# A change to a kernel

A Trainium2 kernel in Tile for eight cores. Each change is traced through the code before it is run; then its result is given, and at the end why.

## The inputs

From the reference program:

~~~python
D_MODEL = 1024
BATCH = 1
SEQ = 1024
DEPTH = 2
N_MIXERS = 2
EXPAND = 2
D_INNER = EXPAND * D_MODEL
CONF_KERNEL = 31
HEADDIM = 64
SSD_HEADS = D_INNER // HEADDIM
SSD_GROUPS = 4
D_STATE = 128
SSD_CONV = 5
CHUNK = 128
SSD_CONV_DIM = D_INNER + 2 * SSD_GROUPS * D_STATE
SSD_IN = D_INNER + SSD_CONV_DIM + 2 * SSD_HEADS
N_CONF_LAYERS = (DEPTH + 1) // 2
N_SSD_LAYERS = DEPTH // 2
EPS = 1e-5
kernel_name = "bidir_conformer_ssd_hybrid"
_drawn_inputs = setup_float32
def setup_float32(seed: int = 0) -> dict:
    key = jax.random.key(0)
    ks = jax.random.split(key, 20)
    f32 = jnp.float32
    NC, NS = N_CONF_LAYERS, N_SSD_LAYERS
    x = jax.random.normal(ks[0], (BATCH, SEQ, D_MODEL), f32)
    norm_w = 1.0 + 0.02 * jax.random.normal(ks[1], (DEPTH, D_MODEL), f32)
    final_norm_w = 1.0 + 0.02 * jax.random.normal(ks[2], (D_MODEL,), f32)
    cm_w_in = jax.random.normal(ks[3], (NC, D_MODEL, 3 * D_INNER), f32) * D_MODEL ** -0.5
    cm_dw_w = jax.random.normal(ks[4], (NC, CONF_KERNEL, D_INNER), f32) * CONF_KERNEL ** -0.5
    cm_dw_b = 0.02 * jax.random.normal(ks[5], (NC, D_INNER), f32)
    cm_ln_w = 1.0 + 0.02 * jax.random.normal(ks[6], (NC, D_INNER), f32)
    cm_ln_b = 0.02 * jax.random.normal(ks[7], (NC, D_INNER), f32)
    cm_w_out = jax.random.normal(ks[8], (NC, D_INNER, D_MODEL), f32) * D_INNER ** -0.5
    ssd_w_in = jax.random.normal(ks[9], (NS, D_MODEL, SSD_IN), f32) * D_MODEL ** -0.5
    ssd_conv_w = jax.random.normal(ks[10], (NS, SSD_CONV, SSD_CONV_DIM), f32) * SSD_CONV ** -0.5
    ssd_conv_b = 0.02 * jax.random.normal(ks[11], (NS, SSD_CONV_DIM), f32)
    u = jax.random.uniform(ks[12], (NS, 2, SSD_HEADS), f32)
    dt0 = jnp.exp(u * (math.log(0.1) - math.log(0.001)) + math.log(0.001))
    ssd_dt_bias = dt0 + jnp.log(-jnp.expm1(-dt0))
    ssd_A_log = jnp.log(jax.random.uniform(ks[13], (NS, 2, SSD_HEADS), f32, 1.0, 16.0))
    ssd_D = 1.0 + 0.1 * jax.random.normal(ks[14], (NS, SSD_HEADS), f32)
    ssd_norm_w = 1.0 + 0.02 * jax.random.normal(ks[15], (NS, D_INNER), f32)
    ssd_w_out = jax.random.normal(ks[16], (NS, D_INNER, D_MODEL), f32) * D_INNER ** -0.5
    return {"x": x, "norm_w": norm_w, "final_norm_w": final_norm_w,
            "cm_w_in": cm_w_in, "cm_dw_w": cm_dw_w, "cm_dw_b": cm_dw_b,
            "cm_ln_w": cm_ln_w, "cm_ln_b": cm_ln_b, "cm_w_out": cm_w_out,
            "ssd_w_in": ssd_w_in, "ssd_conv_w": ssd_conv_w, "ssd_conv_b": ssd_conv_b,
            "ssd_dt_bias": ssd_dt_bias, "ssd_A_log": ssd_A_log, "ssd_D": ssd_D,
            "ssd_norm_w": ssd_norm_w, "ssd_w_out": ssd_w_out}
def setup_float32(seed=0):
    import zlib
    import numpy as np
    out = dict(_drawn_inputs(seed))
    spreads = {}
    factors = {'final_norm_w': 2.783,
     'cm_dw_b': 3.303,
     'cm_ln_w': 5.369,
     'cm_ln_b': 6.457,
     'ssd_conv_b': 2.683,
     'ssd_norm_w': 3.952}
    for name, (base, spread) in spreads.items():
        noise = np.random.default_rng([zlib.crc32(name.encode()), seed]).standard_normal(out[name].shape)
        drawn = base * np.exp(spread * noise) if base else spread * noise
        out[name] = __import__('jax').numpy.asarray(drawn.astype(out[name].dtype))
    for name, factor in factors.items():
        out[name] = (out[name] * factor).astype(out[name].dtype)
    return out
def setup_inputs():
    return {k: jnp.asarray(v).astype(jnp.bfloat16) for k, v in setup_float32(0).items()}
~~~

## The kernel

This version passes the check below. Parts that the changes do not touch are left out, as marked.

~~~python
from contextlib import ExitStack
import concourse.bass as bass
from concourse import mybir
from concourse.replica_groups import PhysicalAddress, get_dma_mask_from_physical, logical_to_physical_core_id
BF = mybir.dt.bfloat16
F32 = mybir.dt.float32
ACT = mybir.ActivationFunctionType
ALU = mybir.AluOpType
ENG = mybir.EngineType
G = [list(range(8))]
EPS = 1e-5
def input_shard_spec():
    return {}
def kernel(tc, ins, outs):
    nc = tc.nc
    x = ins["x"][0]
    out = outs[0][0]
    sdma = nc.sync.dma_start
    gdma = nc.gpsimd.dma_start
    with (
        tc.sbuf_pool(name="const", bufs=1) as cp,
        tc.sbuf_pool(name="big", bufs=1) as bp,
        tc.sbuf_pool(name="work", bufs=2) as wp,
        tc.psum_pool(name="psum", bufs=1) as pp,
        tc.tile_pool(name="dram", bufs=1, space=bass.MemoryType.DRAM) as dp,
        ExitStack() as order,
    ):
        def k4(name, shape):
            return bp.tile(shape, BF, name=name, tag="k4", bufs=7)
        def k2(name, shape):
            return bp.tile(shape, BF, name=name, tag="k2", bufs=10)
        def k8(name, shape):
            return bp.tile(shape, BF, name=name, tag="k8", bufs=4)
        def ps_mm(name="mm"):
            return pp.tile([128, 512], F32, name=name, tag="mm", bufs=4)
        def ps_acc(name="acc"):
            return pp.tile([128, 512], F32, name=name, tag="acc", bufs=2)
        def ps_tp(name="tp"):
            return pp.tile([128, 1024], BF, name=name, tag="tp", bufs=2)
        man = {ENG.SP, ENG.PE, ENG.Activation, ENG.Pool}
        order.enter_context(tc.manual_schedule(engines=man | {ENG.DVE}))
        xt = [k4(f"xt{i}", [128, 2, 1024]) for i in range(4)]
        for i in range(2):
            sdma(out=xt[i][:], in_=x[i * 256:(i + 1) * 256, :].rearrange("(a p) d -> p a d", p=128))
# ... lines 45 to 47 left out
        win = ins["cm_w_in"][0].rearrange("(k p) n -> p k n", p=128)
        wv = [k4(f"w1_{j}", [128, 8, 256]) for j in range(3)]
        for j in range(2):
            sdma(out=wv[j][:], in_=win[:, :, bass.ds(pid * 256 + 2048 * j, 256)])
        for i in range(2, 4):
            sdma(out=xt[i][:], in_=x[i * 256:(i + 1) * 256, :].rearrange("(a p) d -> p a d", p=128))
        sdma(out=wv[2][:], in_=win[:, :, bass.ds(pid * 256 + 4096, 256)])
        dww = cp.tile([32, 256], BF, name="dww")
        nc.vector.memset(dww[:], 0.0)
        sdma(out=dww[0:31, :], in_=ins["cm_dw_w"][0][:, bass.ds(pid * 256, 256)])
        vec = cp.tile([38, 128], BF, name="vec")
        cbias = ins["ssd_conv_b"][0]
        cw = ins["ssd_conv_w"][0]
        rows = lambda v: v.rearrange("(k p) -> k p", p=128)
        sdma(out=vec[0:16, :], in_=rows(ins["cm_ln_w"][0]))
        sdma(out=vec[16:18, :], in_=rows(ins["ssd_norm_w"][0][bass.ds(pid * 256, 256)]))
        sdma(out=vec[18:20, :], in_=rows(ins["cm_dw_b"][0][bass.ds(pid * 256, 256)]))
        sdma(out=vec[20:21, :], in_=rows(cbias[bass.ds(grp * 128 + odd * 512 + 2048, 128)]))
        for b in range(2):
            sdma(out=vec[21 + 5 * b:26 + 5 * b, :], in_=cw[:, bass.ds(pid * 256 + 128 * b, 128)])
        sdma(out=vec[31:36, :], in_=cw[:, bass.ds(grp * 128 + odd * 512 + 2048, 128)])
        sdma(out=vec[36:38, :], in_=rows(cbias[bass.ds(pid * 256, 256)]))
        rowb = cp.tile([128, 5, 4], BF, name="rowb")
        sdma(out=rowb[:, 0:2, :], in_=ins["ssd_dt_bias"][0][:, bass.ds(pid * 4, 4)].partition_broadcast(128))
        sdma(out=rowb[:, 2:4, :], in_=ins["ssd_A_log"][0][:, bass.ds(pid * 4, 4)].partition_broadcast(128))
        sdma(out=rowb[:, 4, :], in_=ins["ssd_D"][0, bass.ds(pid * 4, 4)].partition_broadcast(128))
        warm = cp.tile([128, 512], BF, name="warm")
        nc.vector.memset(warm[:], 0.5)
        def keep_warm(n):
            ps = pp.tile([128, 512], F32, name="wps", tag="tp", bufs=2)
            for _ in range(n):
                nc.tensor.matmul(ps[:], lhsT=warm[:, 0:128], rhs=warm[:], start=True, stop=True)
        keep_warm(15)
        onesf = cp.tile([128, 128], F32, name="onesf")
        nc.gpsimd.memset(onesf[:], 1.0)
        identf = cp.tile([128, 128], F32, name="identf")
        nc.gpsimd.affine_select(out=identf[:], in_=onesf[:], compare_op=ALU.is_equal, fill=0.0, base=0,
                                pattern=[[-1, 128]], channel_multiplier=1)
        ident = cp.tile([128, 128], BF, name="ident")
        nc.vector.tensor_copy(out=ident[:], in_=identf[:])
        mhalf = cp.tile([128, 8], F32, name="mhalf")
        nc.gpsimd.memset(mhalf[:], -0.5)
        vecn = cp.tile([16, 128], BF, name="vecn")
        gdma(out=vecn[:], in_=ins["norm_w"].rearrange("l (k p) -> (l k) p", p=128))
        onemean = cp.tile([128, 1], BF, name="onemean")
        nc.vector.memset(onemean[:], 1.0 / 2048)
# ... lines 94 to 96 left out
        nc.vector.tensor_tensor(out=hid[:], in0=ident[:, 0:32], in1=ident[:, 32:64], op=ALU.add)
        nc.vector.tensor_tensor(out=hid[:], in0=hid[:], in1=ident[:, 64:96], op=ALU.add)
        nc.vector.tensor_tensor(out=hid[:], in0=hid[:], in1=ident[:, 96:128], op=ALU.add)
# ... lines 100 to 102 left out
        dgx = k2("dgx", [128, 8, 128])
        hnT = [k8(f"hnT{h}", [128, 8, 512]) for h in range(2)]
        def sq_x(i):
            nc.scalar.activation(out=junk[:], in_=xt[i][:, 0, :], func=ACT.Square, accum_out=ss[:, 2 * i:2 * i + 1])
            nc.vector.scalar_tensor_tensor(out=h1[:], in0=xt[i][:, 1, :], scalar=1.0, in1=xt[i][:, 1, :], op0=ALU.mult, op1=ALU.mult,
                                           accum_out=ss[:, 2 * i + 1:2 * i + 2])
        def fin_x(i):
            sl = slice(2 * i, 2 * i + 2)
            nc.vector.tensor_scalar(out=rs[:, sl], in0=ss[:, sl], scalar1=1.0 / 1024, scalar2=EPS, op0=ALU.mult, op1=ALU.add)
            nc.gpsimd.tensor_tensor(out=rs[:, sl], in0=rs[:, sl], in1=mhalf[:, 0:2], op=ALU.pow)
        def dg_x(i):
            for t in (2 * i, 2 * i + 1):
                nc.vector.tensor_scalar(out=dgx[:, t, :], in0=ident[:], scalar1=rs[:, t:t + 1], scalar2=None, op0=ALU.mult)
        junk = wp.tile([128, 1024], BF, name="junk", tag="junk", bufs=1)
        h1 = bp.tile([128, 1024], F32, name="h1")
        def xpose(half):
            for k in range(8):
                ps = ps_mm("tx")
                for t in range(4):
                    i = 4 * half + t
                    nc.tensor.matmul(ps[:, t * 128:(t + 1) * 128], lhsT=xt[i // 2][:, i % 2, k * 128:(k + 1) * 128],
                                     rhs=dgx[:, i, :], start=True, stop=True)
                if k % 2 == 0:
                    nc.vector.tensor_scalar(out=hnT[half][:, k, :], in0=ps[:], scalar1=vn[:, k:k + 1], scalar2=None, op0=ALU.mult)
                else:
                    nc.scalar.activation(out=hnT[half][:, k, :], in_=ps[:], func=ACT.Copy, scale=vn[:, k:k + 1])
        def proj(w, cb, half):
            ps = ps_mm()
            for k in range(8):
                nc.tensor.matmul(ps[:], lhsT=w[:, k, cb * 128:(cb + 1) * 128], rhs=hnT[half][:, k, :], start=(k == 0), stop=(k == 7))
            return ps
        upad = []
        for cb in range(2):
            u = k2(f"upad{cb}", [128, 1056])
            nc.vector.memset(u[:, 0:15], 0.0)
            nc.vector.memset(u[:, 1039:1056], 0.0)
            upad.append(u)
        def glu(cb, half, between=None):
            pv = proj(wv[0], cb, half)
            if between:
                between()
            pg = proj(wv[1], cb, half)
            th = wp.tile([128, 512], BF, name="th", tag="th")
            nc.scalar.activation(out=th[:], in_=pg[:], func=ACT.Tanh, scale=0.5)
            nc.vector.scalar_tensor_tensor(out=upad[cb][:, 15 + half * 512:15 + half * 512 + 512], in0=th[:], scalar=1.0,
                                           in1=pv[:], op0=ALU.add, op1=ALU.mult)
# ... lines 149 to 155 left out
        nc.tensor.transpose(vps[:, 0:16], vecn[:], ident[0:16, 0:16])
        vn = cp.tile([128, 16], F32, name="vn")
        nc.vector.tensor_copy(out=vn[:], in_=vps[:, 0:16])
# ... lines 159 to 166 left out
        nc.gpsimd.affine_select(out=trile[:], in_=onesf[:], compare_op=ALU.is_ge, fill=0.0, base=0,
                                pattern=[[1, 128]], channel_multiplier=-1)
        trige = cp.tile([128, 128], F32, name="trige")
        nc.gpsimd.affine_select(out=trige[:], in_=onesf[:], compare_op=ALU.is_ge, fill=0.0, base=0,
# ... lines 171 to 175 left out
        nc.gpsimd.tensor_scalar(out=lsel[:], in0=mask2[:], scalar1=-1.0, scalar2=1.0, op0=ALU.mult, op1=ALU.add)
        glu(0, 0)
        glu(1, 0, between=lambda: xpose(1))
        vps = ps_tp("vps")
        nc.tensor.transpose(vps[:, 0:38], vec[:], ident[0:38, 0:38])
        vc = cp.tile([128, 38], F32, name="vc")
        nc.vector.tensor_copy(out=vc[:], in_=vps[:, 0:38])
        snw = vc[:, 16:18]
        dps = ps_tp("dps")
        for cb in range(2):
            nc.tensor.transpose(dps[:, cb * 32:(cb + 1) * 32], dww[:, cb * 128:(cb + 1) * 128], ident[0:32, 0:32])
        dwT = cp.tile([128, 2, 32], BF, name="dwT")
        nc.vector.tensor_copy(out=dwT[:], in_=dps[:, 0:64].rearrange("p (a b) -> p a b", a=2))
        dwst = cp.tile([128, 2, 4, 8], BF, name="dwst")
        for cb in range(2):
            for q in range(4):
                for cg in range(4):
                    nc.gpsimd.tensor_copy(out=dwst[32 * q:32 * q + 32, cb, cg, :], in_=dwT[32 * cg:32 * cg + 32, cb, 8 * q:8 * q + 8])
        wd = bp.tile([128, 2, 32, 32], BF, name="wd", tag="k5", bufs=1)
        for cb in range(2):
            nc.gpsimd.tensor_tensor(
                out=wd[:, cb],
                in0=dwst[:, cb].rearrange("p g i -> p (g i)").unsqueeze(2).broadcast_to([128, 32, 32]),
# ... lines 199 to 235 stand in the diff
        ur = [k2(f"ur{cb}", [128, 8, 128]) for cb in range(2)]
        dgw = k4("dgw", [128, 16, 128])
        for i in range(16):
            nc.vector.tensor_scalar(out=dgw[:, i, :], in0=ident[:], scalar1=vc[:, i:i + 1], scalar2=None, op0=ALU.mult)
        def zproj(cb, half):
            pz = proj(wv[2], cb, half)
            nc.scalar.activation(out=zs[cb][:, half * 4:half * 4 + 4, :], in_=pz[:].rearrange("p (s t) -> p s t", s=4), func=ACT.Silu)
        def conv31(cb):
            for half in range(2):
                ps = ps_acc("cv")
                for i in range(8):
                    for cg in range(4):
                        nc.tensor.matmul(ps[32 * cg:32 * cg + 32, :], lhsT=wd[:, cb, cg * 8 + i, :],
                                         rhs=usts[cb][:, cg, half * 512 + i:half * 512 + i + 512],
                                         start=(i == 0), stop=(i == 7), tile_position=(0, 32 * cg))
                nc.scalar.activation(out=us[cb][:, half * 4:half * 4 + 4, :], in_=ps[:].rearrange("p (s t) -> p s t", s=4),
                                     func=ACT.Identity, bias=vc[:, 18 + cb:19 + cb])
        zproj(0, 0)
        zproj(0, 1)
# ... lines 255 to 303 stand in the diff
        rstd = cp.tile([128, 128], BF, name="rstd")
        nc.vector.tensor_copy(out=rstd[:], in_=sb2[:, 0:128])
        mrp = ps_tp("mrp")
        nc.tensor.transpose(mrp[:, 0:128], mrc[:], ident[:])
        mrow = cp.tile([128, 128], BF, name="mrow")
# ... lines 309 to 314 stand in the diff
            nc.vector.tensor_tensor(out=yt[:], in0=ur[cb][:, sl, :], in1=rstd[:].unsqueeze(1).broadcast_to([128, 4, 128]), op=ALU.mult)
            ps = ps_mm("ln")
            for j in range(4):
                s = 2 * (4 * q + j) + cb
                reg = ps[:, j * 128:(j + 1) * 128]
                nc.tensor.matmul(reg, lhsT=dgw[:, s, :], rhs=yt[:, j, :], start=True, stop=False)
                nc.tensor.matmul(reg, lhsT=lnr[:, s * 128:(s + 1) * 128], rhs=mrow[:], start=False, stop=True)
            sg = wp.tile([128, 4, 128], BF, name="sg", tag="sg")
            nc.scalar.activation(out=sg[:], in_=ps[:].rearrange("p (a b) -> p a b", a=4), func=ACT.Silu)
            nc.vector.tensor_tensor(out=gT[:, cb, sl, :], in0=sg[:], in1=zr[cb][:, sl, :], op=ALU.mult)
# ... lines 325 to 372 stand in the diff
                col = 21 + 5 * b + t
                nc.vector.tensor_scalar(out=dg[:, b, t, :], in0=ident[:], scalar1=vc[:, col:col + 1], scalar2=None, op0=ALU.mult)
        DI = bp.tile([128, 4, 128], BF, name="DI")
        for h in range(4):
            nc.vector.tensor_scalar(out=DI[:, h, :], in0=ident[:], scalar1=rowf[:, 16 + h:17 + h], scalar2=None, op0=ALU.mult)
        zg = k4("zg", [128, 8, 256])
        rawx = k4("rawx", [128, 2, 1028])
        rawb = k2("rawb", [128, 1028])
        for b in range(2):
            nc.vector.memset(rawx[:, b, 0:2], 0.0)
            nc.vector.memset(rawx[:, b, 1026:1028], 0.0)
        nc.vector.memset(rawb[:, 0:2], 0.0)
        nc.vector.memset(rawb[:, 1026:1028], 0.0)
# ... lines 386 to 409 stand in the diff
            for t in range(4):
                dr = wp.tile([128, 128], BF, name="dr", tag="dr", bufs=4)
                nc.vector.tensor_scalar(out=dr[:], in0=ident[:], scalar1=rsall[:, 4 * half + t, :], scalar2=None, op0=ALU.mult)
# ... lines 413 to 426 stand in the diff
        av = cp.tile([128, 64], F32, name="av")
        def v4(t):
            return t[:].rearrange("p (d c j) -> p d c j", d=2, c=8)
        nc.scalar.activation(out=dtv[:], in_=dt2, func=ACT.Softplus)
        for d in range(2):
            nc.vector.tensor_tensor(out=v4(av)[:, d], in0=v4(dtv)[:, d], in1=arow[:, 4 * d:4 * d + 4].unsqueeze(1).broadcast_to([128, 8, 4]), op=ALU.mult)
        av16 = cp.tile([128, 64], BF, name="av16")
        nc.vector.tensor_copy(out=av16[:], in_=av[:])
        corder = (3, 4, 2, 5, 1, 6, 0, 7)
        def rgen(c, d, eng):
            o = 32 * d + 4 * c
# ... lines 438 to 450 stand in the diff
        pf = ps_mm("pf")
        for d in range(2):
            nc.tensor.matmul(pf[:, 32 * d:32 * d + 32], lhsT=(trile if d == 0 else trige)[:], rhs=av[:, 32 * d:32 * d + 32], start=True, stop=True)
        pt = ps_mm("pt")
        nc.tensor.matmul(pt[:, 0:64], lhsT=onesf[:], rhs=av[:], start=True, stop=True)
        Fc = cp.tile([128, 64], F32, name="Fc")
        nc.vector.tensor_copy(out=Fc[:], in_=pf[:, 0:64])
        wst = cp.tile([128, 64], F32, name="wst")
        nc.vector.tensor_tensor(out=wst[:], in0=pt[:, 0:64], in1=Fc[:], op=ALU.subtract)
        nc.scalar.activation(out=wst[:], in_=wst[:], func=ACT.Exp)
        nc.vector.tensor_tensor(out=wst[:], in0=wst[:], in1=dtv[:], op=ALU.mult)
        dec = cp.tile([128, 64], F32, name="dec")
        nc.scalar.activation(out=dec[:], in_=pt[:, 0:64], func=ACT.Exp)
        expF = cp.tile([128, 64], F32, name="expF")
        nc.scalar.activation(out=expF[:], in_=Fc[:], func=ACT.Exp)
        Es, Xd = {}, {}
        def expo(c):
            pD = ps_mm("pD")
# ... lines 469 to 471 left out
            nc.scalar.activation(out=E[:], in_=pD[:], func=ACT.Exp)
# ... lines 473 to 475 left out
        bown = k2("bown", [128, 1024])
        for half in range(2):
            ps = ps_acc("cv5")
            for t in range(5):
                nc.tensor.matmul(ps[:], lhsT=dg[:, 2, t, :], rhs=rawb[:, half * 512 + t:half * 512 + t + 512], start=(t == 0), stop=(t == 4))
            if half == 0:
                for c in corder[:4]:
                    expo(c)
            nc.scalar.activation(out=bown[:, half * 512:(half + 1) * 512], in_=ps[:], func=ACT.Silu, bias=vc[:, 20:21])
        late = bp.tile([128, 12, 1024], BF, name="late", tag="k32", bufs=1)
        bcT = k4("bcT", [128, 2, 1024])
# ... lines 487 to 490 left out
        with tc.collective(replica_groups=G, shared_outs=[bcT[:]], sems=1, alternate_barrier_sems=True) as cc:
            for arm in tc.SwitchCoreId([ENG.Pool], n=128):
                for to in (arm.logical ^ 1, int(arm.logical)):
                    phys = logical_to_physical_core_id(to, arm.node_id_4)
                    pa = PhysicalAddress.from_phys(phys, node_id=arm.node_id_4)
                    cc.remote_dma(bcT[:, arm.logical % 2, :], bown[:], remote_sem=cc.sems[0], pid=pa.pnc, routing_id=pa.rid,
                                  dma_engine_mask=get_dma_mask_from_physical(arm.pa.phys, phys))
            cc.wait_inc(cc.sems[0], 32, acquire=[bcT[:]])
# ... lines 499 to 501 left out
        xch = k4("xch", [128, 2, 1024])
        def convx(b, half):
            ps = ps_acc("cv5x")
            for t in range(5):
                nc.tensor.matmul(ps[:], lhsT=dg[:, b, t, :], rhs=rawx[:, b, half * 512 + t:half * 512 + t + 512], start=(t == 0), stop=(t == 4))
            nc.scalar.activation(out=xch[:, b, half * 512:(half + 1) * 512], in_=ps[:], func=ACT.Silu, bias=vc[:, 36 + b:37 + b])
# ... lines 508 to 510 left out
        xtm = k4("xtm", [128, 8, 256])
        btm = k2("btm", [128, 8, 128])
        cbs = k4("cbs", [128, 8, 2, 128])
        xw = [k4(f"xw{d}", [128, 8, 4, 64]) for d in range(2)]
        def cbmm(half):
            pcb = pp.tile([128, 512], F32, name="pcb", tag="tp", bufs=2)
            for i in range(4):
                cs = slice((4 * half + i) * 128, (4 * half + i + 1) * 128)
                nc.tensor.matmul(pcb[:, i * 128:(i + 1) * 128], lhsT=bcT[:, 0, cs], rhs=bcT[:, 1, cs], start=True, stop=True)
            nc.vector.tensor_tensor(out=cbs[:, 4 * half:4 * half + 4], in0=pcb[:].rearrange("p (a t) -> p a t", a=4).unsqueeze(2).broadcast_to([128, 4, 2, 128]),
                                    in1=mask2[:].unsqueeze(1).broadcast_to([128, 4, 2, 128]), op=ALU.mult)
        def mmul(c):
            nc.vector.tensor_tensor(out=Mall[:, c], in0=Es[c][:].rearrange("p (h t) -> p h t", h=4).unsqueeze(1).broadcast_to([128, 2, 4, 128]),
                                    in1=cbs[:, c].unsqueeze(2).broadcast_to([128, 2, 4, 128]), op=ALU.mult)
        def xdtm(c):
            xd = Xd[c] = wp.tile([128, 2, 4, 64], BF, name="xd", tag="xd", bufs=4)
            nc.gpsimd.tensor_tensor(out=xd[:], in0=xtm[:, c, :].rearrange("p (h e) -> p h e", h=4).unsqueeze(1).broadcast_to([128, 2, 4, 64]),
                                    in1=v4(dtv)[:, :, c, :].unsqueeze(3).broadcast_to([128, 2, 4, 64]), op=ALU.mult)
        def xtr(half):
            tpx = pp.tile([128, 1024], BF, name="tpx", tag="mm", bufs=4)
            for i in range(4):
                c = 4 * half + i
                for b in range(2):
                    o = i * 256 + b * 128
                    nc.tensor.transpose(tpx[:, o:o + 128], xch[:, b, c * 128:(c + 1) * 128], ident[:])
            nc.vector.tensor_copy(out=xtm[:, 4 * half:4 * half + 4, :], in_=tpx[:].rearrange("p (c f) -> p c f", c=4))
        def xw_fwd(lo, hi):
            nc.vector.tensor_tensor(out=xw[0][:, lo:hi].rearrange("p c h e -> p (c h) e"), in0=xtm[:, lo:hi, :].rearrange("p c (h e) -> p (c h) e", h=4),
                                    in1=wst[:, 4 * lo:4 * hi].unsqueeze(2).broadcast_to([128, 4 * (hi - lo), 64]), op=ALU.mult)
        def xw_bwd_hi(lo, hi):
            nc.vector.tensor_tensor(out=xw[1][:, lo:hi].rearrange("p c h e -> p (c h) e"), in0=xtm[:, lo:hi, :].rearrange("p c (h e) -> p (c h) e", h=4),
                                    in1=wst[:, 32 + 4 * lo:32 + 4 * hi].unsqueeze(2).broadcast_to([128, 4 * (hi - lo), 64]), op=ALU.mult)
        def xw_bwd(c):
            o = 32 + 4 * c
            nc.gpsimd.tensor_tensor(out=xw[1][:, c], in0=xtm[:, c, :].rearrange("p (h e) -> p h e", h=4),
                                    in1=wst[:, o:o + 4].unsqueeze(2).broadcast_to([128, 4, 64]), op=ALU.mult)
        sbw = [bp.tile([128, 256], BF, name=f"sbw{i}", tag="sbw", bufs=3) for i in range(7)]
# ... lines 548 to 551 left out
        def state(step):
            Sps[step] = ps_mm("sS") if step < 4 else pp.tile([128, 512], F32, name="sS", tag="tp", bufs=2)
            smm(step, 0, Sps[step])
        def state_b(step):
            ps = pp.tile([128, 512], F32, name="sT", tag="tp", bufs=2)
            smm(step, 1, ps)
            dst = Hin[:, 6, 1, :] if step == 0 else sbw[step][:]
            nc.scalar.activation(out=dst, in_=ps[:, 0:256], func=ACT.Copy)
        Dh = {}
        def chain(step, d):
# ... lines 562 to 571 left out
            eng.tensor_tensor(out=dh[:].rearrange("p (h e) -> p h e", h=4), in0=Hin[:, c, d, :].rearrange("p (h e) -> p h e", h=4),
                              in1=dec[:, o:o + 4].unsqueeze(2).broadcast_to([128, 4, 64]), op=ALU.mult)
            if d == 1:
                chain2(step, d)
        def chain2(step, d):
            eng = nc.vector if d == 0 else nc.gpsimd
            cn = step + 1 if d == 0 else 6 - step
            eng.tensor_tensor(out=Hin[:, cn, d, :], in0=Dh[step, d][:], in1=Sps[step][:, 0:256] if d == 0 else sbw[step][:], op=ALU.add)
        ysd = k4("ysd", [128, 8, 2, 128])
        ysum = cp.tile([128, 8], F32, name="ysum")
        Ops, Y2, YG = {}, {}, {}
        SEQ = """X5 B1 T2 T3 f2 i4 S0 S1 S2 S3 H0 h1 B2 g7 k1 h2 B3 X3 E1 k2 h3 W3
               O3 E6 Y3 k3 M1 X2 T4 S4 B4 h4
               O4 D3 E0 W2 Y4 k4 M6 Z3 T5 S5 B5 h5
# ... lines 586 to 592 left out
        def outp(c):
            cs = slice(c * 128, (c + 1) * 128)
            pyo = ps_mm("pyo")
# ... lines 596 to 598 left out
        def yoff(c):
            yo = Y2[c] = wp.tile([128, 2, 4, 64], BF, name="yo", tag="yo")
            nc.vector.tensor_tensor(out=yo[:], in0=Ops[c][0][:].rearrange("p (d h e) -> p d h e", d=2, h=4),
                                    in1=v4(expF)[:, :, c, :].unsqueeze(3).broadcast_to([128, 2, 4, 64]), op=ALU.mult)
        def ydiag(c):
            pyd = Ops[c][1]
            for h in range(4):
                hs_ = slice(h * 64, (h + 1) * 64)
# ... lines 607 to 609 left out
                for d in range(2):
                    nc.tensor.matmul(pyd[:, hs_], lhsT=ident[:], rhs=Y2[c][:, d, h, :], start=False, stop=(d == 1))
# ... lines 612 to 614 left out
        def ytr(c):
            yg = YG[c]
            jk = wp.tile([128, 256], BF, name="jk", tag="jk", bufs=1)
            nc.scalar.activation(out=jk[:], in_=yg[:], func=ACT.Square, accum_out=ysum[:, c:c + 1])
            pyt = ps_tp("pyt")
            for b in range(2):
                nc.tensor.transpose(pyt[:, b * 128:(b + 1) * 128], yg[:, b * 128:(b + 1) * 128], ident[:])
            for b in range(2):
                nc.scalar.activation(out=ysd[:, c, b, :], in_=pyt[:, b * 128:(b + 1) * 128], func=ACT.Copy, scale=snw[:, b:b + 1])
        order.close()
        order.enter_context(tc.manual_schedule(engines=man | {ENG.DVE}))
        tpb = ps_tp("tpb")
        for c in range(8):
            nc.tensor.transpose(tpb[:, c * 128:(c + 1) * 128], bcT[:, 0, c * 128:(c + 1) * 128], ident[:])
# ... lines 629 to 644 left out
        ops = {"S": state, "T": state_b, "E": expo, "X": xdtm, "M": mmul, "O": outp, "Y": yoff, "D": ydiag, "Z": yfin, "F": ytr, "W": xw_bwd,
# ... lines 646 to 648 left out
        yr = k4("yr", [128, 8, 2, 128])
        ysr = cp.tile([128, 8], F32, name="ysr")
        with tc.collective(replica_groups=G, shared_outs=[yr[:], ysr[:]], sems=2) as cc:
            n0 = cc.remote_dma_broadcast_einops(yr[:], ysd[:], remote_sem=cc.sems[0], rearrange="R p S c t -> S p R c t")
            n1 = cc.remote_dma_broadcast_einops(ysr[:].unsqueeze(2), ysum[:].unsqueeze(2), remote_sem=cc.sems[1], rearrange="R p S t -> S p R t")
            cc.wait_inc(cc.sems[0], n0, acquire=[yr[:]])
            cc.wait_inc(cc.sems[1], n1, acquire=[ysr[:]])
        keep_warm(14)
        yrf = yr[:].rearrange("p r c t -> p (r c) t")
        po = [ps_acc(f"pq{n}") for n in range(2)]
        for n in range(2):
            for s in range(16):
                nc.tensor.matmul(po[n][:], lhsT=yrf[:, s, :], rhs=wo2[:, s, n * 512:(n + 1) * 512], start=(s == 0), stop=(s == 15))
        t2 = cp.tile([128, 4], F32, name="t2")
        nc.vector.reduce_sum(out=t2[:, 0:1], in_=ysr[:], axis=mybir.AxisListType.X)
        nc.vector.tensor_scalar(out=t2[:, 0:1], in0=t2[:, 0:1], scalar1=1.0 / 2048, scalar2=EPS, op0=ALU.mult, op1=ALU.add)
        nc.gpsimd.tensor_tensor(out=t2[:, 1:2], in0=t2[:, 0:1], in1=mhalf[:, 0:1], op=ALU.pow)
        sq3 = cp.tile([128, 2], F32, name="sq3")
        hw = bp.tile([128, 512], F32, name="hw", tag="k2", bufs=10)
        ob = k2("ob", [128, 1024])
        for n in range(2):
            ns = slice(n * 512, (n + 1) * 512)
            nc.vector.scalar_tensor_tensor(out=h1[:, ns], in0=po[n][:], scalar=t2[:, 1:2], in1=h1[:, ns], op0=ALU.mult, op1=ALU.add)
            nc.scalar.activation(out=junk[:, 0:512], in_=h1[:, ns], func=ACT.Square, accum_out=sq3[:, n:n + 1])
            if n == 0:
                nc.gpsimd.tensor_tensor(out=hw[:], in0=h1[:, ns], in1=fnw[:, ns], op=ALU.mult)
        nc.vector.tensor_tensor(out=t2[:, 2:3], in0=sq3[:, 0:1], in1=sq3[:, 1:2], op=ALU.add)
        nc.vector.tensor_scalar(out=t2[:, 2:3], in0=t2[:, 2:3], scalar1=1.0 / 1024, scalar2=EPS, op0=ALU.mult, op1=ALU.add)
        nc.gpsimd.tensor_tensor(out=t2[:, 3:4], in0=t2[:, 2:3], in1=mhalf[:, 0:1], op=ALU.pow)
        nc.vector.scalar_tensor_tensor(out=ob[:, 512:1024], in0=h1[:, 512:1024], scalar=t2[:, 3:4], in1=fnw[:, 512:1024], op0=ALU.mult, op1=ALU.mult)
# ... lines 679 to 681 left out
        sdma(out=out[0:128, :], in_=ob[:])
        with tc.collective(replica_groups=G, shared_outs=[oa, oc[0], oc[1]], sems=3) as cc:
            for step in range(3):
                for arm in tc.SwitchCoreId([ENG.Pool], n=128):
# ... lines 686 to 689 left out
                    dest = dict(remote_sem=cc.sems[step], pid=to.pnc, routing_id=to.rid, dma_engine_mask=masks[me])
                    mine = range(1, 4) if step == 0 else range(4, 8)
                    if me == 0:
                        if step == 0:
                            cc.wait_entry_barrier(synchronizes=[oa])
                        cc.wait_inc(cc.sems[step], sum(masks[r].bit_count() for r in mine), acquire=[oa if step == 0 else oc[step - 1]])
                    elif me in mine:
                        if step == 0:
                            cc.remote_dma(oa[:, me - 1, :], ob[:], **dest)
                        else:
                            cc.remote_dma(oc[step - 1][:, me - 4, :], ob[:, (step - 1) * 512:step * 512], **dest)
                    elif step == 0:
                        cc.wait_entry_barrier(synchronizes=[oa])
                if step == 0:
                    sdma(out=out[128:512, :].rearrange("(r p) f -> p r f", p=128), in_=oa)
                else:
                    sdma(out=out[512:1024, (step - 1) * 512:step * 512].rearrange("(r p) f -> p r f", p=128), in_=oc[step - 1])
~~~

## The check

Each version is built for the chip and then run in the instruction-level simulator with its race detector on. The run must end, and the outputs must be finite and agree with the reference within bounds. A version can fail by a data race, a semaphore race, a deadlock, NaN or inf, wrong values, a read of memory that it has not written, or a refusal by the build. The simulator fills memory that was never written with NaN and refuses most reads of bytes that still belong to an earlier tile. Tile gives a tile its slot at its first write; tiles of one tag take their slots in the order in which the code first writes them, while other ready work may be reordered; a deadlock over slots is found when the kernel is built.

## Change 1, to the kernel above

~~~diff
--- before.py
+++ after.py
@@ -199,37 +199,52 @@
                 in1=hid[:].unsqueeze(1).broadcast_to([128, 32, 32]), op=ALU.mult)
         wo1 = bp.tile([128, 16, 1024], BF, name="wo1", tag="k32", bufs=1)
         wo1src = ins["cm_w_out"][0].rearrange("(k p) n -> p k n", p=128)
-        usts = []
-        def shift(cb):
-            ust = k8(f"ust{cb}", [128, 4, 1032])
-            ud = dp.tile([128, 1056], BF, name=f"ud{cb}")
-            sdma(out=ud[:], in_=upad[cb][:])
+        usts = [k8(f"ust{cb}", [128, 4, 1032]) for cb in range(2)]
+        uds = [[dp.tile([128, w], BF, name=f"ud{cb}{i}") for i, w in enumerate((527, 529))] for cb in range(2)]
+        def bounce(cb, part):
+            sdma(out=uds[cb][part][:], in_=upad[cb][:, 527 * part:527 + 529 * part])
+        def spread(cb, part):
             for q in range(4):
-                sdma(out=ust[32 * q:32 * q + 32, :, :], in_=ud[:, 8 * q:8 * q + 1032].rearrange("(g c) t -> c g t", c=32))
-            usts.append(ust)
-        glu(0, 1)
+                e = 527 - 8 * q
+                dst, src = (usts[cb][32 * q:32 * q + 32, :, 0:e], uds[cb][0][:, 8 * q:527]) if part == 0 else (
+                    usts[cb][32 * q:32 * q + 32, :, e:1032], uds[cb][1][:, 0:1032 - e])
+                sdma(out=dst, in_=src.rearrange("(g c) t -> c g t", c=32))
+        def wo1_load(c):
+            sdma(out=wo1[:, 4 * c:4 * c + 4, :], in_=wo1src[:, 4 * c:4 * c + 4, :])
         xown = bp.tile([128, 1024], BF, name="xown")
         sdma(out=xown[:], in_=x[bass.ds(pid * 128, 128), :])
-        for c in range(4):
-            sdma(out=wo1[:, 4 * c:4 * c + 4, :], in_=wo1src[:, 4 * c:4 * c + 4, :])
-        shift(0)
         win2 = ins["ssd_w_in"][0].rearrange("(k p) n -> p k n", p=128)
         wbc = bp.tile([128, 8, 128], BF, name="wbc")
+        wx = bp.tile([128, 8, 256], BF, name="wx")
+        wzd = bp.tile([128, 8, 264], BF, name="wzd")
+        lnr = k4("lnr", [128, 2048])
+        wo1_load(0)
+        bounce(0, 0)
+        wo1_load(1)
+        spread(0, 0)
+        bounce(1, 0)
         sdma(out=wbc[:], in_=win2[:, :, bass.ds(grp * 128 + odd * 512 + 4096, 128)])
-        wx = bp.tile([128, 8, 256], BF, name="wx")
+        spread(1, 0)
+        glu(0, 1)
+        bounce(0, 1)
         sdma(out=wx[:], in_=win2[:, :, bass.ds(pid * 256 + 2048, 256)])
-        lnr = k4("lnr", [128, 2048])
+        spread(0, 1)
         nc.vector.memset(lnr[:], 0.0)
         glu(1, 1)
-        shift(1)
-        wzd = bp.tile([128, 8, 264], BF, name="wzd")
+        bounce(1, 1)
         sdma(out=wzd[:, :, 0:256], in_=win2[:, :, bass.ds(pid * 256, 256)])
+        spread(1, 1)
+        wo1_load(2)
+        wo1_load(3)
+        sdma(out=lnr[0:1, :], in_=ins["cm_ln_w"][:, :])
+        sdma(out=lnr[1:2, :], in_=ins["cm_ln_b"][:, :])
         for d in range(2):
             sdma(out=wzd[:, :, 256 + 4 * d:260 + 4 * d], in_=win2[:, :, bass.ds(pid * 4 + (5120 + 32 * d), 4)])
-        sdma(out=lnr[0:1, :], in_=ins["cm_ln_w"][:, :])
-        sdma(out=lnr[1:2, :], in_=ins["cm_ln_b"][:, :])
-        order.close()
-        order.enter_context(tc.manual_schedule(engines=man))
+        rowf = cp.tile([128, 20], F32, name="rowf")
+        nc.vector.tensor_copy(out=rowf[:], in_=rowb[:].rearrange("p a b -> p (a b)"))
+        arow = cp.tile([128, 8], F32, name="arow")
+        nc.scalar.activation(out=arow[:], in_=rowf[:, 8:16], func=ACT.Exp)
+        nc.vector.tensor_scalar(out=arow[:], in0=arow[:], scalar1=-1.0, scalar2=None, op0=ALU.mult)
         zs = [k2(f"zs{cb}", [128, 8, 128]) for cb in range(2)]
         us = [k2(f"us{cb}", [128, 8, 128]) for cb in range(2)]
         zr = [k2(f"zr{cb}", [128, 8, 128]) for cb in range(2)]
@@ -255,49 +270,40 @@
         zproj(1, 0)
         conv31(0)
         conv31(1)
+        usq = [k2(f"usq{cb}", [128, 8, 128]) for cb in range(2)]
+        stl = cp.tile([128, 8, 4], F32, name="stl")
+        str_ = cp.tile([128, 8, 4], F32, name="str_")
+        epsr = cp.tile([128, 8, 4], F32, name="epsr")
+        nc.vector.memset(epsr[:], 0.0)
+        nc.vector.memset(epsr[:].rearrange("p s (c k) -> p (s c) k", k=2)[:, :, 1:2], EPS / 16)
+        mrc = cp.tile([128, 128], BF, name="mrc")
+        nc.vector.memset(mrc[:], 0.0)
+        nc.vector.memset(mrc[:, 1:2], 1.0)
+        mps = ps_mm("mps")
+        for cb in range(2):
+            for half in range(2):
+                sl = slice(4 * half, 4 * half + 4)
+                nc.vector.tensor_tensor(out=usq[cb][:, sl, :], in0=us[cb][:, sl, :], in1=us[cb][:, sl, :], op=ALU.mult)
+        for cb in range(2):
+            for j in range(8):
+                for kind, src in enumerate((us, usq)):
+                    o = 4 * j + 2 * cb + kind
+                    nc.tensor.matmul(mps[:, o:o + 1], lhsT=src[cb][:, j, :], rhs=onemean[:], start=True, stop=True)
+        nc.vector.tensor_tensor(out=stl[:], in0=mps[:, 0:32].rearrange("p (s t) -> p s t", t=4), in1=epsr[:], op=ALU.add)
         zproj(1, 1)
-        keep_warm(4)
-        rowf = cp.tile([128, 20], F32, name="rowf")
-        nc.vector.tensor_copy(out=rowf[:], in_=rowb[:].rearrange("p a b -> p (a b)"))
-        arow = cp.tile([128, 8], F32, name="arow")
-        dum = cp.tile([128, 1], F32, name="dum")
-        nc.scalar.activation(out=arow[:], in_=rowf[:, 8:16], func=ACT.Exp)
-        nc.vector.tensor_scalar(out=arow[:], in0=arow[:], scalar1=-1.0, scalar2=None, op0=ALU.mult)
-        nc.scalar.activation(out=dum[:], in_=onesf[:, 0:1], func=ACT.Silu)
-        with tc.collective(replica_groups=G, shared_outs=[t[:] for t in zr + ur], sems=4) as cc:
-            parts = [(zr[0], zs[0]), (ur[0], us[0]), (ur[1], us[1]), (zr[1], zs[1])]
+        keep_warm(8)
+        with tc.collective(replica_groups=G, shared_outs=[t[:] for t in zr + ur] + [str_[:]], sems=5) as cc:
+            parts = [(zr[0], zs[0]), (ur[0], us[0]), (ur[1], us[1]), (str_, stl), (zr[1], zs[1])]
             incs = [cc.remote_dma_broadcast_einops(r[:], m[:], remote_sem=cc.sems[i], rearrange="R p S t -> S p R t") for i, (r, m) in enumerate(parts)]
             for i, (r, m) in enumerate(parts):
                 cc.wait_inc(cc.sems[i], incs[i], acquire=[r[:]])
-        wo2 = bp.tile([128, 16, 1024], BF, name="wo2")
-        nc.vector.tensor_copy(out=wo2[:, :, 0:1], in_=ur[1][:, 0, 0:16].unsqueeze(2))
-        wo2src = ins["ssd_w_out"][0].rearrange("(k p) n -> p k n", p=128)
-        for c in range(4):
-            sdma(out=wo2[:, 4 * c:4 * c + 4, :], in_=wo2src[:, 4 * c:4 * c + 4, :])
-        fnw = bp.tile([128, 1024], BF, name="fnw")
-        sdma(out=fnw[:], in_=ins["final_norm_w"][:].partition_broadcast(128))
-        st = ps_mm("st")
-        usq = [k2(f"usq{cb}", [128, 8, 128]) for cb in range(2)]
-        for cb in range(2):
-            nc.vector.tensor_tensor(out=usq[cb][:], in0=ur[cb][:], in1=ur[cb][:], op=ALU.mult)
-        for cb in range(2):
-            for j in range(8):
-                nc.tensor.matmul(st[:, 0:1], lhsT=ur[cb][:, j, :], rhs=onemean[:], start=(cb == 0 and j == 0), stop=(cb == 1 and j == 7))
-        st2 = ps_mm("st2")
-        for cb in range(2):
-            for j in range(8):
-                nc.tensor.matmul(st2[:, 0:1], lhsT=usq[cb][:, j, :], rhs=onemean[:], start=(cb == 0 and j == 0), stop=(cb == 1 and j == 7))
         lst = cp.tile([128, 4], F32, name="lst")
-        nc.vector.tensor_copy(out=lst[:, 0:1], in_=st[:, 0:1])
-        nc.vector.tensor_tensor(out=lst[:, 2:3], in0=lst[:, 0:1], in1=lst[:, 0:1], op=ALU.mult)
-        nc.vector.tensor_tensor(out=lst[:, 2:3], in0=st2[:, 0:1], in1=lst[:, 2:3], op=ALU.subtract)
-        nc.vector.tensor_scalar(out=lst[:, 2:3], in0=lst[:, 2:3], scalar1=0.0, scalar2=EPS, op0=ALU.max, op1=ALU.add)
+        nc.vector.reduce_sum(out=lst[:, 0:2], in_=str_[:].rearrange("p r (c k) -> p k (r c)", k=2), axis=mybir.AxisListType.X)
+        nc.vector.scalar_tensor_tensor(out=lst[:, 2:3], in0=lst[:, 0:1], scalar=lst[:, 0:1], in1=lst[:, 1:2], op0=ALU.mult, op1=ALU.subtract)
+        nc.vector.tensor_scalar(out=lst[:, 2:3], in0=lst[:, 2:3], scalar1=-1.0, scalar2=EPS, op0=ALU.mult, op1=ALU.max)
         nc.gpsimd.tensor_tensor(out=lst[:, 3:4], in0=lst[:, 2:3], in1=mhalf[:, 0:1], op=ALU.pow)
         dgl = cp.tile([128, 128], BF, name="dgl")
         nc.vector.tensor_scalar(out=dgl[:], in0=ident[:], scalar1=lst[:, 3:4], scalar2=None, op0=ALU.mult)
-        mrc = cp.tile([128, 128], BF, name="mrc")
-        nc.vector.memset(mrc[:], 0.0)
-        nc.vector.memset(mrc[:, 1:2], 1.0)
         nc.vector.scalar_tensor_tensor(out=mrc[:, 0:1], in0=lst[:, 0:1], scalar=-1.0, in1=lst[:, 3:4], op0=ALU.mult, op1=ALU.mult)
         sb2 = ps_mm("sb2")
         nc.tensor.matmul(sb2[:, 0:128], lhsT=onesb[:], rhs=dgl[:], start=True, stop=True)
@@ -309,6 +315,7 @@
         nc.scalar.activation(out=mrow[:], in_=mrp[:, 0:128], func=ACT.Copy)
         gT = k4("gT", [128, 2, 8, 128])
         po = [ps_acc(f"po{n}") for n in range(2)]
+        keep_warm(4)
         def ln_mm(cb, q):
             sl = slice(4 * q, 4 * q + 4)
             yt = wp.tile([128, 4, 128], BF, name="yt", tag="yt")
@@ -325,48 +332,54 @@
         for cb in range(2):
             for q in range(2):
                 ln_mm(cb, q)
+        po += [ps_mm(f"po{n}") for n in range(2, 4)]
         def wo_mm(n, i):
             cb, r = i // 8, i % 8
-            nc.tensor.matmul(po[n][:], lhsT=gT[:, cb, r, :], rhs=wo1[:, 2 * r + cb, n * 512:(n + 1) * 512], start=(i == 0), stop=(i == 15))
+            nc.tensor.matmul(po[n][:, 0:256], lhsT=gT[:, cb, r, :], rhs=wo1[:, 2 * r + cb, n * 256:(n + 1) * 256], start=(i == 0), stop=(i == 15))
         h1b = k2("h1b", [128, 1024])
-        hs = [k2(f"hs{n}", [128, 4, 128]) for n in range(2)]
-        sq = cp.tile([128, 2], F32, name="sq")
+        hs = [k2(f"hs{n}", [128, 2, 2, 128]) for n in range(2)]
+        sq = cp.tile([128, 4], F32, name="sq")
         def h1_out(n):
-            ns = slice(n * 512, (n + 1) * 512)
-            nc.vector.tensor_tensor(out=h1b[:, ns], in0=po[n][:], in1=xown[:, ns], op=ALU.add)
-            nc.vector.tensor_tensor(out=h1[:, ns], in0=po[n][:], in1=xown[:, ns], op=ALU.add)
-            nc.scalar.activation(out=junk[:, 0:512], in_=h1[:, ns], func=ACT.Square, accum_out=sq[:, n:n + 1])
+            ns = slice(n * 256, (n + 1) * 256)
+            nc.vector.tensor_tensor(out=h1b[:, ns], in0=po[n][:, 0:256], in1=xown[:, ns], op=ALU.add)
+            nc.vector.tensor_tensor(out=h1[:, ns], in0=po[n][:, 0:256], in1=xown[:, ns], op=ALU.add)
+            nc.scalar.activation(out=junk[:, 0:256], in_=h1[:, ns], func=ACT.Square, accum_out=sq[:, n:n + 1])
         def h1_t(n):
             tp = ps_tp("tph")
-            for k in range(4):
-                nc.tensor.transpose(tp[:, k * 128:(k + 1) * 128], h1b[:, (4 * n + k) * 128:(4 * n + k + 1) * 128], ident[:])
-            nc.vector.tensor_tensor(out=hs[n][:], in0=tp[:, 0:512].rearrange("p (k t) -> p k t", k=4),
-                                    in1=vn[:, 8 + 4 * n:12 + 4 * n].unsqueeze(2).broadcast_to([128, 4, 128]), op=ALU.mult)
-        for i in range(16):
-            wo_mm(0, i)
-        h1_out(0)
-        for i in range(5):
-            wo_mm(1, i)
-        h1_t(0)
-        for i in range(5, 16):
-            wo_mm(1, i)
-        h1_out(1)
-        h1_t(1)
-        keep_warm(12)
+            for k in range(2):
+                nc.tensor.transpose(tp[:, k * 128:(k + 1) * 128], h1b[:, (2 * n + k) * 128:(2 * n + k + 1) * 128], ident[:])
+            nc.vector.tensor_tensor(out=hs[n // 2][:, n % 2], in0=tp[:, 0:256].rearrange("p (k t) -> p k t", k=2),
+                                    in1=vn[:, 8 + 2 * n:10 + 2 * n].unsqueeze(2).broadcast_to([128, 2, 128]), op=ALU.mult)
+        for n in range(4):
+            for i in range(16):
+                wo_mm(n, i)
+                if n and i == 6:
+                    h1_t(n - 1)
+            h1_out(n)
+        h1_t(3)
+        keep_warm(6)
         rsm = cp.tile([128, 1], F32, name="rsm")
-        nc.vector.tensor_tensor(out=rsm[:], in0=sq[:, 0:1], in1=sq[:, 1:2], op=ALU.add)
+        nc.vector.reduce_sum(out=rsm[:], in_=sq[:], axis=mybir.AxisListType.X)
         nc.vector.tensor_scalar(out=rsm[:], in0=rsm[:], scalar1=1.0 / 1024, scalar2=EPS, op0=ALU.mult, op1=ALU.add)
-        hr = [k8(f"hr{n}", [128, 8, 4, 128]) for n in range(2)]
+        order.close()
+        order.enter_context(tc.manual_schedule(engines=man))
+        hr = [k8(f"hr{n}", [128, 2, 8, 2, 128]) for n in range(2)]
+        def hrk(k):
+            return hr[k // 4][:, (k % 4) // 2, :, k % 2, :]
         rsall = cp.tile([128, 8, 1], F32, name="rsall")
         rs1 = cp.tile([128, 1], F32, name="rs1")
-        with tc.collective(replica_groups=G, shared_outs=[hr[0][:], hr[1][:], rsall[:]], sems=3) as cc:
-            n0 = cc.remote_dma_broadcast_einops(hr[0][:], hs[0][:], remote_sem=cc.sems[0], repeat="R p k t -> S p R k t")
-            n1 = cc.remote_dma_broadcast_einops(hr[1][:], hs[1][:], remote_sem=cc.sems[1], repeat="R p k t -> S p R k t")
+        with tc.collective(replica_groups=G, shared_outs=[hr[0][:], hr[1][:], rsall[:]], sems=5) as cc:
+            incs = [cc.remote_dma_broadcast_einops(hr[n // 2][:, n % 2], hs[n // 2][:, n % 2], remote_sem=cc.sems[n], repeat="R p k t -> S p R k t")
+                    for n in range(4)]
             nc.gpsimd.tensor_tensor(out=rs1[:], in0=rsm[:], in1=mhalf[:, 0:1], op=ALU.pow)
-            n2 = cc.remote_dma_broadcast_einops(rsall[:], rs1[:], remote_sem=cc.sems[2], repeat="R p f -> S p R f")
-            cc.wait_inc(cc.sems[0], n0, acquire=[hr[0][:]])
-            cc.wait_inc(cc.sems[1], n1, acquire=[hr[1][:]])
-            cc.wait_inc(cc.sems[2], n2, acquire=[rsall[:]])
+            n2 = cc.remote_dma_broadcast_einops(rsall[:], rs1[:], remote_sem=cc.sems[4], repeat="R p f -> S p R f")
+            for n in range(4):
+                cc.wait_inc(cc.sems[n], incs[n], acquire=[hr[n // 2][:, n % 2]])
+            cc.wait_inc(cc.sems[4], n2, acquire=[rsall[:]])
+        wo2 = bp.tile([128, 16, 1024], BF, name="wo2")
+        nc.vector.tensor_copy(out=wo2[:, :, 0:1], in_=rsall[:, 0:1, :].broadcast_to([128, 16, 1]))
+        wo2src = ins["ssd_w_out"][0].rearrange("(k p) n -> p k n", p=128)
+        fnw = bp.tile([128, 1024], BF, name="fnw")
         dg = bp.tile([128, 3, 5, 128], BF, name="dg", tag="k5", bufs=1)
         for b in range(3):
             for t in range(5):
@@ -386,24 +399,23 @@
         jb = [(half, ps_acc("pb")) for half in range(2)]
         def pj(job, n):
             half, ps = job
-            for k in range(4):
-                nc.tensor.matmul(ps[:], lhsT=wbc[:, 4 * n + k, :], rhs=hr[n][:, half * 4:half * 4 + 4, k, :],
-                                 start=(n == 0 and k == 0), stop=(n == 1 and k == 3))
+            for k in (2 * n, 2 * n + 1):
+                nc.tensor.matmul(ps[:], lhsT=wbc[:, k, :], rhs=hrk(k)[:, half * 4:half * 4 + 4, :], start=(k == 0), stop=(k == 7))
         dtr = cp.tile([128, 2, 8, 4], F32, name="dtr")
         def zmm(c, ps, n):
-            for k in range(4):
-                nc.tensor.matmul(ps[:, 0:264], lhsT=hr[n][:, c, k, :], rhs=wzd[:, 4 * n + k, :],
-                                 start=(n == 0 and k == 0), stop=(n == 1 and k == 3))
+            for k in (2 * n, 2 * n + 1):
+                nc.tensor.matmul(ps[:, 0:264], lhsT=hrk(k)[:, c, :], rhs=wzd[:, k, :], start=(k == 0), stop=(k == 7))
         def zout(c, ps):
             nc.vector.scalar_tensor_tensor(out=dtr[:, :, c, :], in0=ps[:, 256:264].rearrange("p (d j) -> p d j", d=2),
                                            scalar=rsall[:, c, :], in1=rowf[:, 0:8].rearrange("p (d j) -> p d j", d=2), op0=ALU.mult, op1=ALU.add)
             nc.scalar.activation(out=zg[:, c, :], in_=ps[:, 0:256], func=ACT.Silu, scale=rsall[:, c, :])
         Rd = [k8(f"Rd{d}", [128, 8, 512]) for d in range(2)]
-        for job in jb:
-            pj(job, 0)
         pz = [ps_mm("pz") for c in range(4)]
-        for c in range(4):
-            zmm(c, pz[c], 0)
+        for n in range(3):
+            for job in jb:
+                pj(job, n)
+            for c in range(4):
+                zmm(c, pz[c], n)
         rsb = k2("rsb", [128, 1024])
         def rsrow(half):
             pr = pp.tile([128, 512], F32, name="pr", tag="tp", bufs=2)
@@ -413,14 +425,14 @@
                 nc.tensor.matmul(pr[:, t * 128:(t + 1) * 128], lhsT=onesb[:], rhs=dr[:], start=True, stop=True)
             nc.scalar.activation(out=rsb[:, half * 512:(half + 1) * 512], in_=pr[:], func=ACT.Copy)
         for c in range(4):
-            zmm(c, pz[c], 1)
+            zmm(c, pz[c], 3)
             zout(c, pz[c])
             if c > 1:
                 rsrow(c - 2)
         for c in range(4, 8):
             ps = ps_mm("pz")
-            zmm(c, ps, 0)
-            zmm(c, ps, 1)
+            for n in range(4):
+                zmm(c, ps, n)
             zout(c, ps)
         dt2 = dtr[:].rearrange("p d c j -> p (d c j)")
         dtv = cp.tile([128, 64], F32, name="dtv")
@@ -438,13 +450,16 @@
             eng.tensor_tensor(out=Rd[d][:, c, :].rearrange("p (h l) -> p h l", h=4), in0=mask2[:, d, :].unsqueeze(1).broadcast_to([128, 4, 128]),
                               in1=av16[:, o:o + 4].unsqueeze(2).broadcast_to([128, 4, 128]), op=ALU.mult)
         for job in jb:
-            pj(job, 1)
+            pj(job, 3)
+        for c in range(4):
+            sdma(out=wo2[:, 4 * c:4 * c + 4, :], in_=wo2src[:, 4 * c:4 * c + 4, :])
+        sdma(out=fnw[:], in_=ins["final_norm_w"][:].partition_broadcast(128))
         for half, ps in jb:
             nc.vector.tensor_tensor(out=rawb[:, 2 + half * 512:514 + half * 512], in0=ps[:], in1=rsb[:, half * 512:(half + 1) * 512], op=ALU.mult)
         def xproj(b, half):
             ps = ps_mm("px")
             for k in range(8):
-                nc.tensor.matmul(ps[:], lhsT=wx[:, k, b * 128:(b + 1) * 128], rhs=hr[k // 4][:, half * 4:half * 4 + 4, k % 4, :],
+                nc.tensor.matmul(ps[:], lhsT=wx[:, k, b * 128:(b + 1) * 128], rhs=hrk(k)[:, half * 4:half * 4 + 4, :],
                                  start=(k == 0), stop=(k == 7))
             nc.vector.tensor_tensor(out=rawx[:, b, 2 + half * 512:514 + half * 512], in0=ps[:], in1=rsb[:, half * 512:(half + 1) * 512], op=ALU.mult)
         xproj(0, 0)
~~~

### Trace

1. The diff, hunk by hunk.
   - Hunk 1a: `ud{cb}` becomes four DRAM tiles, 527 and 529 columns wide. `shift` becomes `bounce` and `spread`. Both `usts` (tag k8) are declared up front.
   - Hunk 1b: the SP loads are reordered, and `rowf`/`arow` move up. `order.close()` moves down, so DVE stays in manual order longer.
   - Hunk 2a: LayerNorm sums move before the exchange, using `usq` from `us`, `mps` (tag mm), `stl`, `str_` and `epsr`. `mrc` moves up, and `dum`, `st` and `st2` go.
   - Hunk 2b: the collective has five semaphores and carries `str_`. The `lst` arithmetic changes.
   - Hunks 3 and 4: a `keep_warm(4)` is added. `po` gains two mm tiles, and 256 columns of each of the four are used. `hs`, `hr` and `sq` are reshaped, and the second collective has five semaphores. `wo2` and `fnw` are declared later.
   - Hunks 5 and 6: `pj`, `zmm` and `xproj` read through `hrk`. The `wo2`/`fnw` loads follow `pj(job, 3)`.

2. Bounce geometry. `upad[cb][:, 527 * part:527 + 529 * part]` gives 0:527 for part 0 and 527:1056 for part 1, widths 527 and 529. `glu(cb, 0)` writes 15:527 and the memset writes 0:15, so part 0 is complete after half 0. Part 1 is columns 527:1039 from half 1 plus the zeros at 1039:1056. `glu(0, 0)` and `glu(1, 0)` both precede the part 0 bounces. `glu(0, 1)` precedes `bounce(0, 1)`, and `glu(1, 1)` precedes `bounce(1, 1)`.

3. Spread geometry. The old rule was `ust[t] = ud[8q + t]`.
   - q=0: e=527, and part 1 fills 527:1032 from 0:505.
   - q=2: e=511, source 16:527 (511 wide), then 511:1032 from 0:521.
   - q=3: e=503, source 24:527, then 503:1032 from 0:529, exactly the tile's width.

   Column e maps to old column 8q+e=527, the first of part 1. The top column conv31 reads is 512+7+511=1030, inside 1032. Every byte read is written.

4. Are the DRAM round trips ordered? The Trainium skill's DMA page says two DMAs on one queue are not ordered, so a completion wait is needed. `uds` are `dp.tile` objects, and Tile tracks their write and read and makes the wait. If the four shared one slot of the bufs=1 pool, the first writes are (0,0), (1,0), (0,1), (1,1), and each earlier tile's spread is issued before the next bounce. No cycle forms either way.

5. Slots of k8 (4): hnT0, hnT1, ust0, ust1, hr0, hr1, Rd0, Rd1. The last hnT reader is `zproj(1, 1)`, before the collective that writes `hr`. The last ust reader is `conv31(1)`, before Rd. `hr` holds 2·8·2·128·2 = 8192 bytes, as before.

6. Slots of k2 (10). First writes run dgx, upad0, upad1, zs0, zs1, us0, us1, usq0, usq1 (nine). The exchange outputs zr0, zr1, ur0 and ur1 then make thirteen, so three reuse old slots.
   - Could they wait on something later? dgx ends with `xpose(1)` and the upads with their second bounce, all earlier. Three freed slots serve three needs.
   - `h1b`, `hs0` and `hs1` then take what the sends of zs/us and the `mps` matmuls release.

   No slot waits on a later instruction of its own queue.

7. k4 (7): xt0..3 and wv0..2 fill it; lnr's first write is the memset, dgw follows, then gT. The xt tiles are last read in `xpose(1)`, before that memset. DVE in manual order therefore does not block here.

8. DVE in-order, the rest. The `usq` products wait for ACT's `us`; `stl` waits for PE's 32 matmuls, which PE issues before `zproj(1, 1)`. In `ln_mm`, DVE's yt feeds PE, ACT writes sg, and DVE takes gT next. In the output loop DVE's order is h1_out(0), hs of 0, h1_out(1), and so on. PE's `h1_t(n - 1)` at i=6 needs only h1_out(n-1), already queued. There is no loop.

9. PSUM. mm (4), acc (2) and tp (2) fill eight banks. The mm order is zproj tiles, mps, the last zproj, sb2, four ln tiles, po2, po3, then four pz. The ln tiles are evacuated by ACT before po2/po3 need their slots, and `h1_out(2)`/`h1_out(3)` free po2/po3 before the last pz. pb reuses po0/po1 after h1_out(0) and (1).
   - Do `start=True` matmuls into one mps bank destroy each other? By the skill's PSUM page `first_mm` clears bits, not data. Each column is a one-matmul group with o = 4j+2cb+kind, 0..31 all distinct, so the data stays.
   - The six interleaved groups (four pz, two pb) each have a separate bank.

10. The statistics. `lhsT=src[cb][:, j, :]` gives tokens of block j on partitions, so `stl[p, j, 2cb+kind]` is a partial for core j. `"R p S t -> S p R t"` delivers `[p, R, t]`. `reduce_sum` over `"p r (c k) -> p k (r c)"` has strides 4 and 2 with counts 8 and 2, which merge into stride 2, count 16. epsr puts EPS/16 on sixteen k=1 entries, so lst[1] = E[x²]+EPS. Next comes mean²−lst[1], then −1 times it and max EPS: var+EPS, positive before the pow. 1/2048 is exact in bf16, and the sums are fp32. `stl` has only one PSUM input, which the VectorE allows. `mrc` column 0 is written after its memsets, in DVE order.

11. The 256-wide output. `wo1[:, 2 * r + cb, n * 256:(n + 1) * 256]` at n=0,1,2,3 covers 0:1024, `xown` and `h1` likewise. The transposes take blocks 2n and 2n+1; vn columns 8+2n:10+2n are the matching layer-1 weights, ending at 16. `sq` has four written columns before `reduce_sum`. All four wo1 chunks are loaded first.

12. `hrk(k)`: k=0 gives hr[0][:, 0, :, 0]; k=3 gives hr[0][:, 1, :, 1]; k=6 gives hr[1][:, 1, :, 0]. Send n writes `hr[n // 2][:, n % 2]` with inner index 0/1, so chunk k=2n+inner matches. `zmm(c, pz[c], n)` for n=0,1,2 then 3 covers k=0..7, with start at 0 and stop at 7. `pj` does the same, its n=3 part before rawb is read. For c=4..7 the loop covers n=0..3. The four `wait_inc` lines acquire exactly the halves that hrk reads.

13. Semaphores. In each collective every one of five transfers has its own semaphore, and each wait uses that transfer's own count: `incs[i]`, or `incs[n]` and `n2`. Within either of these two collectives no semaphore serves two of the five transfers. The second collective waits for all five before leaving.

14. `wo2`: a DVE copy from `rsall[:, 0:1, :]` broadcast to 16 writes column 0, after rsall is acquired, then four DMAs overwrite all 16 rows. `fnw` is fully loaded. Both are read only near the end in the printed lines. The loads overlap the bcT collective, which touches neither buffer.

15. `rowf` and `arow` now precede their readers with `rowb` already queued. `dum` has no printed reader left; lines left out cannot be judged. Added space is three tiles of 128 bytes of data, small, and the full total cannot be formed.

16. Weighing. No fault was found in coverage, slots, banks, semaphores or arithmetic. The riskiest new access is the reading of `hr` halves as they arrive, closed by `cc.wait_inc(cc.sems[n], incs[n], acquire=[hr[n // 2][:, n % 2]])`. The remaining doubt is the builder's handling of partial acquires and the unseen lines. The forecast is a pass.

Verdict before the run: it passes the check (chance of passing: 83 in 100).

### Result

The version passed the check.

## Why change 1 passed

A near version was refused by the build:

~~~text
AssertionError: tensor_scalar on nc.gpsimd: op0=add and op1=pow must each be one of bypass, add, subtract, mult, max, min, is_equal, is_gt, is_ge, is_le, is_lt, the Pool engine's TENSOR_SCALAR op set (neuron-cc: NCC_IXCG966 "Instruction engine check failed (Pool)"; a bit-vector op pair is a Vector-engine-only form there, NCC_IBIR766). not_equal and the bit-vector ops run on nc.vector.tensor_scalar; divide, pow, mod and abs_max on neither engine's tensor_scalar
~~~

From that version to this one:

~~~diff
--- before.py
+++ after.py
@@ -274,4 +274,7 @@
         stl = cp.tile([128, 8, 4], F32, name="stl")
         str_ = cp.tile([128, 8, 4], F32, name="str_")
+        epsr = cp.tile([128, 8, 4], F32, name="epsr")
+        nc.vector.memset(epsr[:], 0.0)
+        nc.vector.memset(epsr[:].rearrange("p s (c k) -> p (s c) k", k=2)[:, :, 1:2], EPS / 16)
         mrc = cp.tile([128, 128], BF, name="mrc")
         nc.vector.memset(mrc[:], 0.0)
@@ -287,5 +290,5 @@
                     o = 4 * j + 2 * cb + kind
                     nc.tensor.matmul(mps[:, o:o + 1], lhsT=src[cb][:, j, :], rhs=onemean[:], start=True, stop=True)
-        nc.vector.tensor_copy(out=stl[:], in_=mps[:, 0:32].rearrange("p (s t) -> p s t", t=4))
+        nc.vector.tensor_tensor(out=stl[:], in0=mps[:, 0:32].rearrange("p (s t) -> p s t", t=4), in1=epsr[:], op=ALU.add)
         zproj(1, 1)
         keep_warm(8)
@@ -298,6 +301,6 @@
         nc.vector.reduce_sum(out=lst[:, 0:2], in_=str_[:].rearrange("p r (c k) -> p k (r c)", k=2), axis=mybir.AxisListType.X)
         nc.vector.scalar_tensor_tensor(out=lst[:, 2:3], in0=lst[:, 0:1], scalar=lst[:, 0:1], in1=lst[:, 1:2], op0=ALU.mult, op1=ALU.subtract)
-        nc.vector.tensor_scalar(out=lst[:, 2:3], in0=lst[:, 2:3], scalar1=-1.0, scalar2=0.0, op0=ALU.mult, op1=ALU.max)
-        nc.gpsimd.tensor_scalar(out=lst[:, 3:4], in0=lst[:, 2:3], scalar1=EPS, scalar2=-0.5, op0=ALU.add, op1=ALU.pow)
+        nc.vector.tensor_scalar(out=lst[:, 2:3], in0=lst[:, 2:3], scalar1=-1.0, scalar2=EPS, op0=ALU.mult, op1=ALU.max)
+        nc.gpsimd.tensor_tensor(out=lst[:, 3:4], in0=lst[:, 2:3], in1=mhalf[:, 0:1], op=ALU.pow)
         dgl = cp.tile([128, 128], BF, name="dgl")
         nc.vector.tensor_scalar(out=dgl[:], in0=ident[:], scalar1=lst[:, 3:4], scalar2=None, op0=ALU.mult)
~~~

The place where the build could most easily have refused this version is the inverse square root of the LayerNorm variance. The near version folded the epsilon into that step on Pool: `nc.gpsimd.tensor_scalar(out=lst[:, 3:4], in0=lst[:, 2:3], scalar1=EPS, scalar2=-0.5, op0=ALU.add, op1=ALU.pow)`. The message names exactly that pair, `op0=add and op1=pow`, and says that `pow` is allowed on neither engine's `tensor_scalar`. The rule comes from the message.

The passing version keeps the form `nc.gpsimd.tensor_tensor(out=lst[:, 3:4], in0=lst[:, 2:3], in1=mhalf[:, 0:1], op=ALU.pow)`, with `mhalf` memset to -0.5.

The epsilon then has to enter earlier. `epsr` holds `EPS / 16` at the sixteen k=1 places of each partition. It is added when `mps` is copied out, and every core's `stl` carries its own two of those places into `str_`. After the exchange `reduce_sum` adds 8 × 2 = 16 of them, so `lst[:, 1:2]` is E[x²] + EPS. Mean² minus that, times -1, is variance + EPS, and the max with EPS keeps the base of the power positive.

The exchange itself is held by each part's own semaphore and its `acquire=`: the declared count orders the later reads of those buffers.

On a chip. No chip run of this version is shown, and a pass in the simulator leaves that open.

The trace in hindsight. The forecast was right. Step 10 decided it on values: the sixteen EPS/16 terms and the positive base recount correctly. It passed over the operator rule, saying only "positive before the pow", so the legality that the near version lost was not tested.
Step 6 is false in "First writes run dgx, upad0, upad1": every line from the definition of `dg_x` to the `upad` memsets is printed and none calls it, so both `upad` tiles are written before `dgx`. Its count of thirteen and the three freed slots hold.
Step 1 is false in placing `xproj` and the `wo2`/`fnw` loads in hunks 5 and 6: they stand in the seventh hunk.
Step 13 is false in "The second collective waits for all five before leaving": `cc.wait_inc` declares counts, and later uses of the acquired buffers wait for them.
The pass settles the doubt over partial acquires, for the simulator.

To carry over. When a scalar constant is folded into a power on Pool, check both operators of the `tensor_scalar` pair against the allowed set, and where the constant moves across an exchange, count how many copies the later sum adds.
